# A change to a kernel

A Trainium2 kernel in raw Bass for eight cores. Each change is traced through the code before it is run; then its result is given, and at the end why.

## The inputs

From the reference program:

~~~python
D_MODEL = 1024
BATCH = 8
SEQ = 2048
DEPTH = 1
EPS = 1e-6
MLA_HEADS = 8
MLA_NOPE = 64
MLA_ROPE = 32
MLA_VDIM = 64
MLA_Q_RANK = 384
MLA_KV_RANK = 256
MLA_QK = MLA_NOPE + MLA_ROPE
MLA_WIDTH = MLA_HEADS * MLA_VDIM
ROPE_THETA = 10000.0
Q_BLOCK = 128
GLA_HEADS = 4
GLA_DK = D_MODEL // 2
GLA_DV = D_MODEL
GLA_HK = GLA_DK // GLA_HEADS
GLA_HV = GLA_DV // GLA_HEADS
GLA_GATE_RANK = 16
GLA_GATE_NORM = 16.0
GLA_CHUNK = 64
SPLITS = (MLA_Q_RANK, MLA_KV_RANK, MLA_ROPE, MLA_WIDTH,
          GLA_DK, GLA_DK, GLA_DV, GLA_GATE_RANK, GLA_DV,
          D_MODEL, D_MODEL)
D_IN = sum(SPLITS)
def setup_inputs(seed: int = 0) -> dict:
    key = jax.random.key(seed)
    ks = jax.random.split(key, 20)
    def w(k, shape, fan_in):
        return jax.random.normal(k, shape, jnp.float32) * fan_in ** -0.5
    def gain(k, shape):
        return 1.0 + 0.02 * jax.random.normal(k, shape, jnp.float32)
    x = jax.random.normal(ks[0], (BATCH, SEQ, D_MODEL), jnp.float32)
    positions = (jnp.arange(SEQ, dtype=jnp.int32)[None, :]
                 + jax.random.randint(ks[1], (BATCH, 1), 0, 64, dtype=jnp.int32))
    return {
        'x': x,
        'positions': positions,
        'g_in': gain(ks[2], (DEPTH, D_MODEL)),
        'w_in': w(ks[3], (DEPTH, D_MODEL, D_IN), D_MODEL),
        'g_q': gain(ks[4], (DEPTH, MLA_Q_RANK)),
        'w_uq': w(ks[5], (DEPTH, MLA_Q_RANK, MLA_HEADS * MLA_QK), MLA_Q_RANK),
        'g_kv': gain(ks[6], (DEPTH, MLA_KV_RANK)),
        'w_ukv': w(ks[7], (DEPTH, MLA_KV_RANK, MLA_HEADS * (MLA_NOPE + MLA_VDIM)), MLA_KV_RANK),
        'w_gla_gate': w(ks[8], (DEPTH, GLA_GATE_RANK, GLA_DK), GLA_GATE_RANK),
        'b_gla_gate': 0.01 * jax.random.normal(ks[9], (DEPTH, GLA_DK), jnp.float32),
        'g_gla': gain(ks[10], (DEPTH, GLA_HV)),
        'w_proj_mla': w(ks[11], (DEPTH, MLA_WIDTH, D_MODEL), MLA_WIDTH),
        'w_proj_gla': w(ks[12], (DEPTH, GLA_DV, D_MODEL), GLA_DV),
        'w_out': w(ks[13], (DEPTH, D_MODEL, D_MODEL), D_MODEL),
        'g_final': gain(ks[14], (D_MODEL,)),
    }
~~~

## The kernel

This version passes the check below. Parts that the changes do not touch are left out, as marked.

~~~python
import math
import numpy as np
import concourse.bass as bass
import concourse.mybir as mybir
from concourse.bass_utils import run_bass_kernel_spmd
F32 = mybir.dt.float32
BF16 = mybir.dt.bfloat16
I32 = mybir.dt.int32
AF = mybir.ActivationFunctionType
ALU = mybir.AluOpType
DSZ = {F32: 4, BF16: 2, I32: 4}
S = 2048
D = 1024
NT = 16
NC4 = 4
EPS = 1e-6
DIN = 6320
C_CQ, C_CKV, C_KR, C_ZM, C_QG, C_KG, C_VG, C_ALR, C_ZG, C_GM, C_GG = (
    0, 384, 640, 672, 1184, 1696, 2208, 3232, 3248, 4272, 5296)
NXB = 4
NPT = 3
UNITS = 40
SCALE = 96.0 ** -0.5
TWO_PI = 2 * math.pi
C1 = 6.28125
C2 = TWO_PI - C1
class Arena:
    def __init__(self, nc, nbytes):
        self.t = nc.alloc_sbuf_tensor("arena", [128, nbytes // 4], F32)
        self.nbytes = nbytes
        self.top = 0
        self.views = {F32: self.t}
    def at(self, off, dtype, n):
        sz = DSZ[dtype]
        assert off % 4 == 0 and off + n * sz <= self.nbytes, ("SBUF arena overflow", off, n * sz, self.nbytes)
        if dtype not in self.views:
            self.views[dtype] = self.t.bitcast(dtype)
        return self.views[dtype][:, off // sz: off // sz + n]
    def tile(self, dtype, n, align=64):
        off = (self.top + align - 1) // align * align
        self.top = off + n * DSZ[dtype]
        return self.at(off, dtype, n)
class Banks:
    def __init__(self, nc):
        self.full = [nc.alloc_semaphore(f"bank{b}_full") for b in range(8)]
        self.drained = [nc.alloc_semaphore(f"bank{b}_drained") for b in range(8)]
        self.n_full = [0] * 8
        self.n_drained = [0] * 8
        self.of = {}
    def take(self, key, b, drains=1, fills=1):
        before = self.n_drained[b]
        self.n_full[b] += fills
        self.n_drained[b] += drains
        self.of[key] = (b, self.n_full[b], before, self.n_drained[b])
class Engine:
    def __init__(self, e):
        self.e = e
        self.seen = {}
    def wait_ge(self, sem, value):
        if value > self.seen.get(sem.name, 0):
            self.seen[sem.name] = value
            self.e.wait_ge(sem, value)
BLOCKS = ("qg", "kg", "vg0", "vg1", "zg0", "zg1", "zm", "wpm", "gm0", "gm1", "pg0", "gg0", "pg1", "gg1", "wo0", "wo1")
def r3(ap, a):
    return ap.rearrange("p (a b) -> p a b", a=a)
def k3(dram2d):
    return dram2d.rearrange("(kc p) n -> p kc n", p=128)
PIECES = {"lat": 8, "sm": 8, "X1": 3, "X2": 3, "q": 3, "k": 2, "v": 4, "qg": 8, "kg": 8}
def group(key):
    n = PIECES[key[0]]
    return [("F", key, k) for k in range(n)]
def order_front():
    def quarters(c):
        q0 = group(("lat", c, 0))
        if c > 0:
            q0 += group(("k", 0, c - 1)) + group(("v", 0, c - 1))
        q0 += group(("lat", c, 1)) + [("ones", c, 0)]
        q1 = group(("lat", c, 2)) + [("ones", c, 1)] + group(("lat", c, 3))
        q2 = [("ones", c, 2)] + group(("lat", c, 4)) + [("ones", c, 3)] + group(("sm", c)) + [("ones", c, 4)]
        q3 = group(("q", 0, c)) + group(("X1", c)) + group(("X2", c)) if c < 3 else []
        return [q0, q1, q2, q3]
    beside = {0: [("sin", 1)], 1: [("rtr", 0, 0), ("rtr", 0, 1)],
              2: [("rtr", 1, 0), ("rtr", 1, 1), ("rtr", 2, 0), ("rtr", 2, 1)], 3: [("rtr", 3, 0), ("rtr", 3, 1)]}
    out = [("xs", 0), ("xn", 0), ("xs", 1), ("sin", 0)]
    for t in range(NT):
        if t + 1 < NT:
            out.append(("xn", t + 1))
        out += [("xt", t), ("xc", t)]
        out += quarters(t // 4 - 1)[t % 4] if t >= 4 else beside[t]
        if t + 2 < NT:
            out.append(("xs", t + 2))
    for part in quarters(3):
        out += part
    return out
def attention_units():
    return [(p, c, hh, k) for p in range(4) for c in range(NC4) for hh in range(2) for k in range(2 * c + 2)]
N_QKG = (6, 7, 7, 12)
def order_attention():
    units = attention_units()
    qkg = [(w, l, c) for c in range(NC4) for l in range(4) for w in ("qg", "kg")]
    out = []
    fill, done, cost, total = [], 0, 0.0, 1.0
    def weight(u):
        p, c, hh, k = units[u]
        return 0.6 + 0.6 if k == 2 * c + 1 else 1.0
    ends = [v for v, (p, c, hh, k) in enumerate(units) if k == 2 * c + 1]
    for u in range(len(units) + 5):
        if u < len(units):
            if u % UNITS == 0:
                p = u // UNITS
                groups = []
                if p == 0:
                    groups += [("X1", 3), ("X2", 3), ("q", 0, 3), ("k", 0, 3), ("v", 0, 3)]
                mine = [qkg.pop(0) for _ in range(N_QKG[p])]
                if p + 1 < 4:
                    for c in range(NC4):
                        groups += [("q", p + 1, c), mine.pop(0), ("k", p + 1, c), ("v", p + 1, c)]
                groups += mine
                out += fill[done:]
                fill, done, cost = [f for g in groups for f in group(g)], 0, 0.0
                total = sum(weight(v) for v in range(u, u + UNITS))
            out.append(("S", u))
        if u - 3 in ends:
            out.append(("rcp", ends.index(u - 3)))
        if 2 <= u < len(units) + 2:
            out.append(("PV", u - 2))
        if u - 4 in ends:
            out.append(("scale", ends.index(u - 4)))
        if u < len(units):
            cost += weight(u)
            until = min(len(fill), int(math.ceil(len(fill) * cost / total)))
            out += fill[done:until]
            done = until
    return out
def order_gates():
    chains = [(c, l) for c in range(NC4) for l in range(4)]
    out = []
    for i in range(2 * NT):
        out.append(("vg", i // 2, i % 2))
        if i % 2 == 0:
            j = i // 2
            out += [("gate",) + chains[j], ("gexp",) + chains[j], ("gln",) + chains[j], ("scan",) + chains[j]]
            if j > 0:
                out += [("gexps",) + chains[j - 1], ("gmul",) + chains[j - 1]]
    out += [("gexps",) + chains[-1], ("gmul",) + chains[-1]]
    return out
def order_gla():
    zg = [("zg", m, c) for c in range(NC4) for m in range(8)]
# ... lines 149 to 152 left out
    for i in range(2 * NT + 3):
        if done < len(groups):
            out.append(groups[done])
            done += 1
        if i + 1 < 2 * NT - 2:
            out.append(("kst", i + 1))
        if i < 2 * NT:
            out.append(("st0", i))
        if 0 <= i - 1 < 2 * NT:
            out.append(("st1", i - 1))
        if 0 <= i - 2 < 2 * NT:
            out.append(("st2a", i - 2))
        if 0 <= i - 3 < 2 * NT:
            out.append(("st2b", i - 3))
    return out + groups[done:]
def order_merge():
    return [(which, m, c) for which in ("ym", "yg") for m in range(8) for c in range(NC4)]
def build_program():
    nc = bass.Bass("TRN2", target_bir_lowering=False)
    def din(name, shape, dt=F32):
        return nc.dram_tensor(name, shape, dt, kind="ExternalInput").ap()
# ... lines 174 to 178 left out
    wsm_d = din("w_small", [128, 8 * 128])
    wblk_d = din("w_blocks", [len(BLOCKS) * 128, 4096])
    gq_d = din("g_q", [128, 3])
    wuq_d = din("w_uq", [128, 3 * 768])
    gkv_d = din("g_kv", [128, 2])
    wukv_d = din("w_ukv", [128, 2 * 1024])
    wgg_d = din("w_gla_gate", [16, 512])
    bgg_d = din("b_gla_gate", [128, 4])
    ggla_d = din("g_gla", [128, 2])
    gfin_d = din("g_final", [1, D])
    out_d = nc.dram_tensor("out", [S, D], F32, kind="ExternalOutput").ap()
    A = Arena(nc, 212736)
    psum = nc.alloc_psum_tensor("psum", [128, 4096], F32)
    psum_b = psum.bitcast(BF16)
    B = Banks(nc)
    def bank(i):
        return psum[:, i * 512:(i + 1) * 512]
    def bank2(i):
        return r3(psum[:, i * 512:(i + 2) * 512], 2)
    def bank_b(i):
        return psum_b[:, i * 1024:(i + 1) * 1024]
    hT = r3(A.tile(BF16, 8 * S), 8)
    slots = [A.tile(BF16, 4096) for _ in range(4)]
    off_oT = (A.top + 63) // 64 * 64
    oT = r3(A.tile(BF16, 4 * S), 4)
    junk = A.tile(BF16, D)
    ident_b = A.tile(BF16, 128)
    ident_f = A.tile(F32, 128)
    ones_b = A.tile(BF16, 128)
    maskb = A.tile(BF16, 128)
    mask01 = A.tile(BF16, 128)
    eps_t = A.tile(F32, 1)
    half_t = A.tile(F32, 1)
    mhalf = A.tile(F32, 2)
    lnq_t = A.tile(F32, 1)
    sign_t = A.tile(F32, 1)
    gq_t = A.tile(F32, 3)
    gkv_t = A.tile(F32, 2)
    ggl_t = A.tile(F32, 2)
    nbg_t = A.tile(F32, 4)
    dec = r3(A.tile(F32, 4 * NT), 4)
    posi = A.tile(I32, NT)
    posf = A.tile(F32, NT)
    freqrow = A.tile(F32, 16)
    st0 = A.tile(F32, 3 * NT)
    ss4 = [A.tile(F32, 6) for _ in range(2)]
    iota_i = junk.bitcast(I32)[:, 0:128]
    base = (A.top + 63) // 64 * 64
    o_Q, o_V, o_PT, o_rc, o_K = 0, 16384, 28672, 34816, 38912
    o_cq, o_ckv, o_QR, o_wuq, o_wukv, o_qg, o_kg, o_end = 55296, 67584, 75776, 83968, 88576, 92672, 109056, 125440
    assert base + o_end <= A.nbytes, (base + o_end, A.nbytes)
    def at(off, dtype, n):
        return A.at(base + off, dtype, n)
    Qall = r3(at(o_Q, BF16, 4 * S), 4)
    alr = at(o_Q, F32, S)[96:128, :]
    wga = at(o_Q + 8192, F32, 512)[96:128, :]
    V = [r3(at(o_V + 6144 * i, BF16, NT * 192), NT) for i in range(2)]
    PT = [r3(at(o_PT + 2048 * i, BF16, 1024), 2) for i in range(NPT)]
    rc = [at(o_rc + 2048 * i, F32, 512) for i in range(2)]
    Kall = r3(at(o_K, BF16, 4 * S), 4)
    cqT = r3(at(o_cq, BF16, 3 * S), 3)
    ckvT = r3(at(o_ckv, BF16, 2 * S), 2)
    QR = [at(o_QR + 4096 * i, BF16, S) for i in range(2)]
    wuq = r3(at(o_wuq, BF16, 3 * 768), 3)
    wukv = r3(at(o_wukv, BF16, 2 * 1024), 2)
    qgT = r3(at(o_qg, BF16, 4 * S), 4)
    kgT = r3(at(o_kg, BF16, 4 * S), 4)
    cosT = A.at(off_oT, F32, S)
    sinT = A.at(off_oT + 8192, F32, S)
    rep = [at(o_Q + 8192, F32, S), at(o_K + 8192, F32, S)]
    ang = [at(o_QR + 2048 * i, F32, 512) for i in range(4)]
    ang_i = [at(o_QR + 2048 * i, I32, 512) for i in range(4)]
    sq = [at(o_V + 6144 + 1024 * i, BF16, 512) for i in range(4)]
    rtmp = [at(o_V + 10240 + 2048 * i, F32, 512) for i in range(4)]
    krope = at(o_rc, BF16, S)
    krt = [slots[i].bitcast(F32)[:, 1536:2048] for i in range(2)]
    xs = [at(o_qg + 4096 * i, F32, D) for i in range(NXB)]
    xn = [at(o_kg + 2048 * i, BF16, D) for i in range(2)]
    gin_bc = at(o_kg + 4096, F32, D)
    ropet = [at(o_kg + 8192 + 2048 * i, F32, 512) for i in range(4)]
    gA = [at(o_K + 2048 * i, F32, 512) for i in range(2)]
    gB = [at(o_K + 4096 + 2048 * i, F32, 512) for i in range(2)]
    gC = [at(o_K + 8192 + 2048 * i, F32, 512) for i in range(2)]
# ... lines 262 to 264 left out
    zu = [at(o_K + 1024 * i, BF16, 512) for i in range(3)]
    vg = r3(at(o_cq, BF16, NT * 1024), NT)
    Sbf = [[r3(at(o_wukv + 2048 * p + 1024 * i, BF16, 512), 2) for i in range(2)] for p in range(2)]
    zgT = r3(at(0, BF16, 8 * S), 8)
    Sst = [r3(at(32768 + 2048 * p, F32, 512), 2) for p in range(2)]
    AmT = [r3(at(36864 + 512 * i, BF16, 256), 2) for i in range(2)]
    kstT = [r3(at(37888 + 512 * i, BF16, 256), 2) for i in range(2)]
    ogn = [junk[:, 512 * i:512 * (i + 1)] for i in range(2)]
    mT = r3(at(o_qg, BF16, 8 * S), 8)
    woutb = r3(at(o_K, BF16, 8 * D), 2)
    yt = [at(32768 + 2048 * i, F32, 512) for i in range(2)]
    yu = [at(36864 + 1024 * i, BF16, 512) for i in range(2)]
    xf = [at(o_cq + 4096 * i, F32, D) for i in range(NXB)]
    oout = [at(o_cq + 16384 + 4096 * i, F32, D) for i in range(2)]
    gfin_bc = at(o_cq + 24576, F32, D)
    slots.append(at(o_cq + 28672, BF16, 4096))
    fst = st0
    UN = attention_units()
    FRONT, ATTN, GATES, GLA, MERGE = order_front(), order_attention(), order_gates(), order_gla(), order_merge()
    NU = len(UN)
    ENDS = [u for u, (p, c, hh, k) in enumerate(UN) if k == 2 * c + 1]
    def unit_n0(u):
        p, c, hh, k = UN[u]
        return 256 if k == 2 * c + 1 else 0
    def block_of(u):
        p, c, hh, k = UN[u]
        return (p * NC4 + c) * 2 + hh
    def block_ends(u):
        p, c, hh, k = UN[u]
        return k == 2 * c + 1
    n_misc = 0
    for st in FRONT + ATTN:
        if st[0] == "xt":
            B.take(st, 2)
        elif st[0] == "rtr":
            B.take(st, n_misc % 2)
            n_misc += 1
        elif st[0] == "ones" and st[2] in (0, 3):
            B.take(("norm",) + (st[1], (2, 4)[st[2] // 3]), n_misc % 2)
            n_misc += 1
        elif st[0] == "F" and st[2] == 0:
            if st[1][0] == "lat":
                B.take(st[1], 3 + st[1][2])
            else:
                B.take(st[1], n_misc % 2)
                n_misc += 1
        elif st[0] == "S":
            B.take(st, 2 + 2 * (st[1] % 2))
        elif st[0] == "PV" and block_ends(st[1]):
            n = block_of(st[1])
            B.take(("O", n), 6 + n % 2, fills=0)
    evac = {}
    for st in GATES:
        if st[0] == "vg":
            B.take(st, len(evac) % 3)
            evac[st] = ("dve", "act")[len(evac) % 2]
        elif st[0] == "gate":
            B.take(st, 3 + (st[1] * 4 + st[2]) % 4)
    n_z = 0
    for st in GLA:
        if st[0] in ("zg", "zm"):
# ... lines 326 to 337 left out
    for n, st in enumerate(MERGE):
# ... lines 339 to 343 left out
    sem = nc.alloc_semaphore
# ... lines 345 to 349 left out
    W = {}
    def load(name, slot, after, kcn=8):
        n_loads[slot] += 1
        i = BLOCKS.index(name)
        W[name] = (slot, n_loads[slot], r3(slots[slot], kcn), slots[slot], wblk_d[i * 128:(i + 1) * 128, :], after)
    load("qg", 2, None)
# ... lines 356 to 359 left out
    load("zg1", 3, ("kg", 3, 3))
    load("zm", 0, ("vg", NT - 1, 0))
    load("wpm", 1, ("vg", NT - 1, 1), 4)
    load("gm0", 2, ("zg", 3, 3))
    load("gm1", 3, ("zg", 7, 3))
    load("pg0", 4, None)
    load("gg0", 0, ("zm", 3, 3))
    load("pg1", 1, ("y", "ym", 7, 3))
    load("gg1", 2, ("g", "ym", 3, 3))
    wcq = [r3(slots[0][:, 1024 * j:1024 * (j + 1)], 8) for j in range(3)]
    wckv = r3(slots[1][:, 0:2048], 8)
    wsm = r3(slots[1][:, 2048:3072], 8)
    g_const, v_const, g_vones, g_gcon = sem("g_const"), sem("v_const"), sem("g_vones"), sem("g_gcon")
    d_xs = [sem(f"d_xs{i}") for i in range(NXB)]
    d_gin, d_pos, d_small = sem("d_gin"), sem("d_pos"), sem("d_small")
    a_xss, g_xms, g_xrs, v_xn = sem("a_xss"), sem("g_xms"), sem("g_xrs"), sem("v_xn")
    v_ang, a_sin = sem("v_ang"), sem("a_sin")
    a_sq, p_ones, a_lln, a_lrs = sem("a_sq"), sem("p_ones"), sem("a_lln"), sem("a_lrs")
    v_w = sem("v_w")
    v_kr1, v_kr, v_qr = sem("v_kr1"), sem("v_kr"), sem("v_qr")
    d_k0 = [sem(f"d_k0_{c}") for c in range(NC4)]
    d_q0 = [sem(f"d_q0_{c}") for c in range(NC4)]
    d_k1 = sem("d_k1")
    d_q = [None] + [sem(f"d_q{p}") for p in range(1, 4)]
    p_pv, a_rln, a_rc = sem("p_pv"), sem("a_rln"), sem("a_rc")
    d_wga, d_gla = sem("d_wga"), sem("d_gla")
    a_gexp, a_gln, v_scan, a_dec, a_gB, a_gC = (
        sem("a_gexp"), sem("a_gln"), sem("v_scan"), sem("a_dec"), sem("a_gB"), sem("a_gC"))
    v_qmul, v_kmul = sem("v_qmul"), sem("v_kmul")
    v_kst, a_sbf, a_oss, g_oms, g_ors = sem("v_kst"), sem("a_sbf"), sem("a_oss"), sem("g_oms"), sem("g_ors")
    v_zm, g_wg, v_yu, v_mT = sem("v_zm"), sem("g_wg"), sem("v_yu"), sem("v_mT")
    d_gfin = sem("d_gfin")
    d_wout = [sem("d_wout0"), sem("d_wout1")]
    d_xf = [sem(f"d_xf{i}") for i in range(NXB)]
    a_fss, a_fln, a_frs, v_oo = sem("a_fss"), sem("a_fln"), sem("a_frs"), sem("v_oo")
    d_out = [sem("d_out0"), sem("d_out1")]
    def full(key):
        b, n, _, _ = B.of[key]
        return B.full[b], n
    def drained(key):
        b, _, _, after = B.of[key]
        return B.drained[b], after
    LAST_O = [("O", 30), ("O", 31)]
    LAST_OT = ("ot", 2 * NT - 1)
    def sp_program(engine):
        e = Engine(engine)
        def load_x(t):
            engine.dma_start(out=xs[t % NXB], in_=x_d[t * 128:(t + 1) * 128, :]).then_inc(d_xs[t % NXB], 16)
        engine.dma_start(out=posi, in_=pos_d).then_inc(d_pos, 16)
        load_x(0)
        engine.dma_start(out=gin_bc, in_=gin_d.to_broadcast([128, D])).then_inc(d_gin, 16)
        for t in range(1, NXB):
            load_x(t)
        engine.dma_start(out=gq_t, in_=gq_d).then_inc(d_small, 16)
        engine.dma_start(out=gkv_t, in_=gkv_d).then_inc(d_small, 16)
# ... lines 415 to 417 left out
        for c in range(NC4):
            sl = slice(c * 512, (c + 1) * 512)
            e.wait_ge(v_kr, c + 1)
            for hf in range(2):
                engine.dma_start(out=Kall[64 + 16 * hf:80 + 16 * hf, 0:2, sl], in_=krope[32 * hf:32 * hf + 16, sl].unsqueeze(1).to_broadcast([16, 2, 512])).then_inc(d_k0[c], 16)
            if c < 3:
                e.wait_ge(v_qr, 2 * c + 2)
                for h in range(2):
                    for hf in range(2):
                        engine.dma_start(out=Qall[64 + 16 * hf:80 + 16 * hf, h, sl], in_=QR[hf][16 * h:16 * h + 16, sl]).then_inc(d_q0[c], 16)
        e.wait_ge(*full(("rtr", 3, 0)))
        e.wait_ge(*full(("rtr", 3, 1)))
        for hf in range(2):
            engine.dma_start(out=Kall[64 + 16 * hf:80 + 16 * hf, 2:4, :], in_=krope[32 * hf:32 * hf + 16, :].unsqueeze(1).to_broadcast([16, 2, S])).then_inc(d_k1, 16)
        e.wait_ge(v_qr, 8)
        sl = slice(3 * 512, 4 * 512)
        for h in range(2):
            for hf in range(2):
                engine.dma_start(out=Qall[64 + 16 * hf:80 + 16 * hf, h, sl], in_=QR[hf][16 * h:16 * h + 16, sl]).then_inc(d_q0[3], 16)
        e.wait_ge(g_gcon, 1)
        engine.dma_start(out=wga[16:32, :], in_=wgg_d).then_inc(d_wga, 16)
        engine.dma_start(out=nbg_t, in_=bgg_d).then_inc(d_gla, 16)
        engine.dma_start(out=ggl_t, in_=ggla_d).then_inc(d_gla, 16)
        for p in range(1, 4):
            if p >= 2:
                e.wait_ge(p_pv, UNITS * (p - 1))
            for h in range(2 * p, 2 * p + 2):
                for hf in range(2):
                    engine.dma_start(out=Qall[64 + 16 * hf:80 + 16 * hf, h % 4, :], in_=QR[hf][16 * h:16 * h + 16, :]).then_inc(d_q[p], 16)
        e.wait_ge(*drained(LAST_OT))
        engine.dma_start(out=gfin_bc, in_=gfin_d.to_broadcast([128, D])).then_inc(d_gfin, 16)
        for t in range(NXB):
            engine.dma_start(out=xf[t], in_=x_d[t * 128:(t + 1) * 128, :]).then_inc(d_xf[t], 16)
# ... lines 451 to 463 left out
    def pool_program(engine):
        e = Engine(engine)
        TT = engine.tensor_tensor
        def load_slot(name):
            slot, _, _, dst, src, after = W[name]
            if after is not None:
                e.wait_ge(*full(after))
            engine.dma_start(out=dst, in_=src).then_inc(d_slot[slot], 16)
        engine.iota(iota_i, [[1, 128]], base=0, channel_multiplier=-1).then_inc(g_const, 1)
        for j in range(16):
            fj = float(np.float32(10000.0) ** np.float32(-j / 16.0))
# ... lines 475 to 485 left out
        for st in FRONT:
# ... lines 487 to 495 left out
            elif st[0] == "xs":
# ... lines 497 to 500 left out
                e.wait_ge(g_xms, t + 1)
                TT(out=rs, in0=ms, in1=mhalf[:, 0:1], op=ALU.pow).then_inc(g_xrs, 1)
        e.wait_ge(v_kr, 4)
        e.wait_ge(*full(("norm", 3, 4)))
# ... lines 505 to 515 left out
        engine.tensor_scalar(out=nbg_t, in0=nbg_t, scalar1=-1.0, scalar2=None, op0=ALU.mult).then_inc(g_gcon, 1)
        load_slot("zg0")
        load_slot("zg1")
        e.wait_ge(p_pv, NU)
        engine.memset(rmask, 1.0).then_inc(g_gcon, 1)
        e.wait_ge(g_gcon, 3)
# ... lines 522 to 524 left out
        for u in range(2 * NT):
# ... lines 526 to 530 left out
            e.wait_ge(g_oms, u + 1)
            TT(out=ss[:, 4:6], in0=ss[:, 2:4], in1=mhalf[:, 0:2], op=ALU.pow).then_inc(g_ors, 1)
        load_slot("gm1")
        e.wait_ge(*drained(LAST_OT))
        load_slot("pg0")
        load_slot("gg0")
        def gains(name):
            slot, n, w = W[name][0:3]
            e.wait_ge(d_slot[slot], 16 * n)
            for par in range(2):
                half = w.rearrange("p (k two) n -> p k two n", two=2)[:, :, par, :]
                engine.tensor_scalar(out=half, in0=half, scalar1=ggl_t[:, par:par + 1], scalar2=None, op0=ALU.mult).then_inc(g_wg, 1)
# ... lines 543 to 550 left out
    def pe_program(engine):
        e = Engine(engine)
        def bank_free(key):
            b, _, before, _ = B.of[key]
            e.wait_ge(B.drained[b], before)
            return b
        def evacuated(key):
            e.wait_ge(*drained(key))
        def weights(name):
            slot, n, w = W[name][0:3]
            e.wait_ge(d_slot[slot], 16 * n)
            return w
        def last_of(key, mm):
            mm.then_inc(full(key)[0], 1)
        def hT_ready(c):
            for t in range(4 * c, 4 * c + 4):
                evacuated(("xt", t))
# ... lines 568 to 624 left out
        for st in FRONT:
            if st[0] == "rtr":
                _, g, idx = st
                e.wait_ge(v_const, 2)
                e.wait_ge(a_sin, 2 * (g // 2) + idx + 1)
                b = bank_free(st)
# ... lines 631 to 634 left out
            elif st[0] == "xt":
# ... lines 636 to 638 left out
                for kc in range(8):
                    mm = engine.transpose(out=bank_b(b)[:, kc * 128:(kc + 1) * 128], in_=xn[t % 2][:, kc * 128:(kc + 1) * 128], identity=ident_b)
                last_of(st, mm)
            elif st[0] == "F":
# ... lines 643 to 653 left out
                mm.then_inc(B.full[b] if j in (2, 4) else p_ones, 1)
        for st in ATTN:
            if st[0] == "S":
                u = st[1]
                p, c, hh, k2 = UN[u]
                i = (2 * p + hh) % 4
                b = bank_free(st)
                if u < 2:
                    for j in range(3):
                        evacuated(("lat", 3, j))
                evacuated(("q", p, c))
                if p == 0:
                    e.wait_ge(d_q0[c], 64)
                else:
                    e.wait_ge(d_q[p], 64)
                for m in range(2):
                    kt = 2 * k2 + m
                    j = kt - 4 * c
                    n0 = 128 * j if j > 0 else 0
                    evacuated(("k", p, kt // 4))
                    if p == 0:
                        e.wait_ge(d_k0[kt // 4], 32)
                    else:
                        e.wait_ge(d_k1, 32)
                    mm = engine.matmul(bank(b + m)[:, n0:512], lhsT=Kall[0:96, i, kt * 128:(kt + 1) * 128], rhs=Qall[0:96, i, c * 512 + n0:(c + 1) * 512], start=True, stop=(j < 0))
                    if j >= 0:
                        mm = engine.matmul(bank(b + m)[:, n0:n0 + 128], lhsT=ident_b, rhs=maskb, start=False, stop=True)
                last_of(st, mm)
            elif st[0] == "PV":
                u = st[1]
                p, c, hh, k2 = UN[u]
                n = block_of(u)
                evacuated(("S", u))
                e.wait_ge(g_vones, 1 if p % 2 == 0 else 2)
                b = B.of["O", n][0]
                if k2 == 0:
                    bank_free(("O", n))
                for m in range(2):
                    kt = 2 * k2 + m
                    j = kt - 4 * c
                    n0 = 128 * j if j > 0 else 0
                    evacuated(("v", p, kt // 4))
                    mm = engine.matmul(bank(b)[:, n0:512], lhsT=V[p % 2][:, kt, 64 * hh:64 * hh + 128], rhs=PT[u % NPT][:, m, n0:512], start=(kt == 0), stop=(kt == 4 * c + 3))
                mm.then_inc(p_pv, 1)
            elif st[0] == "F":
                piece(st[1], st[2])
        for st in GATES:
            if st[0] == "vg":
                _, t, hp = st
                w = weights(("vg0", "vg1")[hp])
                b = bank_free(st)
                for kc in range(8):
                    mm = engine.matmul(bank(b), lhsT=hT[:, kc, t * 128:(t + 1) * 128], rhs=w[:, kc, :], start=(kc == 0), stop=(kc == 7))
                last_of(st, mm)
            elif st[0] == "gate":
                _, c, l = st
                e.wait_ge(d_wga, 16)
                evacuated(("sm", c))
                b = bank_free(st)
                last_of(st, engine.matmul(bank(b), lhsT=wga[:, l * 128:(l + 1) * 128], rhs=alr[:, c * 512:(c + 1) * 512], start=True, stop=True))
        for st in GLA:
            if st[0] in ("zg", "zm"):
# ... lines 716 to 767 left out
        for st in MERGE:
# ... lines 769 to 797 left out
    def act_program(engine):
        e = Engine(engine)
        def filled(key):
            e.wait_ge(*full(key))
            return B.of[key][0]
        def evacuated(key):
            e.wait_ge(*drained(key))
        e.wait_ge(v_const, 4)
        e.wait_ge(g_const, 23)
        n_sq = 0
        for st in FRONT:
# ... lines 809 to 835 left out
            elif st[0] == "ones" and st[2] in (2, 4):
                _, c, j = st
                b = filled(("norm", c, j))
                i = 0 if j == 2 else 2
                engine.activation(out=rtmp[i], in_=bank(b), func=AF.Ln, scale=1.0 / (384.0 if j == 2 else 256.0), bias=eps_t).then_inc(B.drained[b], 1)
                evacuated(("norm", c, j))
                if c > 0:
                    for jj in range(3) if j == 2 else range(3, 5):
                        evacuated(("lat", c - 1, jj))
                engine.activation(out=rtmp[i + 1], in_=rtmp[i], func=AF.Exp, scale=-0.5).then_inc(a_lrs, 1)
            elif st[0] == "F" and st[1][0] == "q" and st[2] == 2:
                _, p, c = st[1]
# ... lines 848 to 858 left out
        for st in ATTN:
            if st[0] == "S":
# ... lines 861 to 863 left out
                if u >= NPT:
                    e.wait_ge(p_pv, u - NPT + 1)
                elif u == 0:
                    for j in range(5):
                        evacuated(("lat", 3, j))
                engine.activation(out=PT[u % NPT][:, :, n0:512], in_=bank2(b)[:, :, n0:512], func=AF.Exp, scale=SCALE).then_inc(B.drained[b], 1)
            elif st[0] == "rcp":
                n_o = st[1]
# ... lines 872 to 879 left out
                if n_o >= 2:
                    evacuated(("O", n_o - 2))
                e.wait_ge(p_pv, u + 1)
                engine.activation(out=rc[k][slo:slo + 64, :], in_=bank(b)[slo:slo + 64, :], func=AF.Ln).then_inc(a_rln, 1)
                e.wait_ge(a_rln, n_o + 1)
                engine.activation(out=rc[k][slo:slo + 64, :], in_=rc[k][slo:slo + 64, :], func=AF.Exp, scale=-1.0).then_inc(a_rc, 1)
        e.wait_ge(p_pv, NU)
        e.wait_ge(g_gcon, 2)
        for st in GATES:
# ... lines 889 to 892 left out
            elif st[0] == "gexp":
# ... lines 894 to 896 left out
                if j >= 2:
                    e.wait_ge(a_gC, j - 1)
                engine.activation(out=gA[j % 2], in_=bank(b), func=AF.Exp, scale=-1.0, bias=nbg_t[:, l:l + 1]).then_inc(B.drained[b], 1)
            elif st[0] == "gln":
                _, c, l = st
                j = 4 * c + l
                evacuated(("gate", c, l))
                if j >= 2:
                    e.wait_ge(v_qmul, j - 1)
                engine.activation(out=gB[j % 2], in_=gA[j % 2], func=AF.Ln, bias=1.0, scale=1.0).then_inc(a_gln, 1)
            elif st[0] == "gexps":
                _, c, l = st
                j = 4 * c + l
                e.wait_ge(v_scan, j + 1)
                engine.activation(out=dec[:, l, 4 * c:4 * c + 4], in_=r3(gA[j % 2], 4)[:, :, 127], func=AF.Exp, scale=-1.0 / 16).then_inc(a_dec, 1)
                engine.activation(out=gB[j % 2], in_=gA[j % 2], func=AF.Exp, scale=-1.0 / 16, bias=lnq_t).then_inc(a_gB, 1)
                if j >= 2:
                    e.wait_ge(v_kmul, j - 1)
                engine.activation(out=gC[j % 2], in_=gA[j % 2], func=AF.Exp, scale=1.0 / 16).then_inc(a_gC, 1)
        n_zm = 0
        for st in GLA:
# ... lines 918 to 950 left out
        for n, st in enumerate(MERGE):
            b = filled(("g",) + st)
            engine.activation(out=yt[n % 2], in_=bank(b), func=AF.Tanh, scale=0.5).then_inc(B.drained[b], 1)
        for t in range(NT):
            ss, ln, rs = (fst[:, 3 * t + k:3 * t + k + 1] for k in range(3))
            evacuated(("f", t, 0))
            eps = eps_t
            if t == NT - 1:
                engine.activation(out=junk[:, 0:512], in_=xf[t % NXB][:, 0:512], func=AF.Square, accum_out=ss).then_inc(a_fss, 1)
                e.wait_ge(a_fss, t + 1)
                eps = half_t
                engine.activation(out=eps, in_=ss, func=AF.Identity, scale=1.0 / D, bias=eps_t).then_inc(a_fln, 1)
                evacuated(("f", t, 1))
                e.wait_ge(a_fln, t + 1)
                engine.activation(out=junk[:, 512:1024], in_=xf[t % NXB][:, 512:1024], func=AF.Square, accum_out=ss).then_inc(a_fss, 1)
            else:
                evacuated(("f", t, 1))
                engine.activation(out=junk, in_=xf[t % NXB], func=AF.Square, accum_out=ss).then_inc(a_fss, 1)
            last = t // (NT - 1)
            e.wait_ge(a_fss, t + 1 + last)
            engine.activation(out=ln, in_=ss, func=AF.Ln, scale=1.0 / D, bias=eps).then_inc(a_fln, 1)
            e.wait_ge(a_fln, t + 1 + last)
            engine.activation(out=rs, in_=ln, func=AF.Exp, scale=-0.5).then_inc(a_frs, 1)
    def dve_program(engine):
        e = Engine(engine)
        def filled(key):
            e.wait_ge(*full(key))
            return B.of[key][0]
        def evacuated(key):
            e.wait_ge(*drained(key))
        TT, TS, STT, CP = engine.tensor_tensor, engine.tensor_scalar, engine.scalar_tensor_tensor, engine.tensor_copy
        e.wait_ge(g_const, 1)
        TS(out=ident_f, in0=iota_i, scalar1=0, scalar2=None, op0=ALU.is_equal).then_inc(v_const, 1)
        e.wait_ge(v_const, 1)
        CP(out=ident_b, in_=ident_f).then_inc(v_const, 1)
        TS(out=maskb, in0=iota_i, scalar1=0, scalar2=-30000.0, op0=ALU.is_lt, op1=ALU.mult).then_inc(v_const, 1)
        TS(out=mask01, in0=iota_i, scalar1=0, scalar2=None, op0=ALU.is_ge).then_inc(v_const, 1)
        e.wait_ge(g_const, 17)
        e.wait_ge(d_pos, 16)
        CP(out=posf, in_=posi).then_inc(v_ang, 1)
        e.wait_ge(v_ang, 1)
        TT(out=r3(ang[0][:, 0:256], NT), in0=posf.unsqueeze(2).to_broadcast([128, NT, 16]), in1=freqrow.unsqueeze(1).to_broadcast([128, NT, 16]), op=ALU.mult).then_inc(v_ang, 1)
        e.wait_ge(v_ang, 2)
        TS(out=ang[0][:, 256:512], in0=ang[0][:, 0:256], scalar1=math.pi / 2, scalar2=None, op0=ALU.add).then_inc(v_ang, 1)
        e.wait_ge(v_ang, 3)
        TS(out=ang_i[2], in0=ang[0], scalar1=1.0 / TWO_PI, scalar2=None, op0=ALU.mult).then_inc(v_ang, 1)
        e.wait_ge(v_ang, 4)
        CP(out=ang[3], in_=ang_i[2]).then_inc(v_ang, 1)
        e.wait_ge(v_ang, 5)
        STT(out=ang[1], in0=ang[3], scalar=-C1, in1=ang[0], op0=ALU.mult, op1=ALU.add).then_inc(v_ang, 1)
        e.wait_ge(v_ang, 6)
        STT(out=ang[0], in0=ang[3], scalar=-C2, in1=ang[1], op0=ALU.mult, op1=ALU.add).then_inc(v_ang, 1)
        e.wait_ge(v_ang, 7)
        TS(out=ang[2], in0=ang[0], scalar1=math.pi, scalar2=-TWO_PI, op0=ALU.is_gt, op1=ALU.mult)
        TS(out=ang[3], in0=ang[0], scalar1=-math.pi, scalar2=TWO_PI, op0=ALU.is_lt, op1=ALU.mult).then_inc(v_ang, 1)
        e.wait_ge(v_ang, 8)
        TT(out=ang[1], in0=ang[0], in1=ang[2], op=ALU.add).then_inc(v_ang, 1)
        e.wait_ge(v_ang, 9)
        TT(out=ang[0], in0=ang[1], in1=ang[3], op=ALU.add).then_inc(v_ang, 1)
        e.wait_ge(v_ang, 10)
        TS(out=ang[1], in0=ang[0], scalar1=math.pi, scalar2=-math.pi, op0=ALU.min, op1=ALU.max).then_inc(v_ang, 1)
        def piece_done(key):
            kind = key[0]
            if kind == "X2":
                c = key[1]
                sl = slice(c * 512, (c + 1) * 512)
                for idx in range(2):
                    evacuated(("rtr", c, idx))
                if c > 0:
                    e.wait_ge(v_qr, 2 * c)
                b = filled(("X1", c))
                TT(out=ropet[0], in0=bank(b), in1=cosT[:, sl], op=ALU.mult)
                TT(out=ropet[3], in0=bank(b), in1=sinT[:, sl], op=ALU.mult).then_inc(B.drained[b], 1)
                b = filled(("X2", c))
                TT(out=ropet[1], in0=bank(b), in1=sinT[:, sl], op=ALU.mult)
                TT(out=ropet[2], in0=bank(b), in1=cosT[:, sl], op=ALU.mult).then_inc(B.drained[b], 1)
                evacuated(("X1", c))
                evacuated(("X2", c))
                TT(out=QR[0][:, sl], in0=ropet[0], in1=ropet[1], op=ALU.subtract).then_inc(v_qr, 1)
                TT(out=QR[1][:, sl], in0=ropet[2], in1=ropet[3], op=ALU.add).then_inc(v_qr, 1)
            elif kind in ("q", "k"):
                _, p, c = key
                sl = slice(c * 512, (c + 1) * 512)
                if p >= 2:
                    e.wait_ge(p_pv, UNITS * (p - 1))
                dst = Qall if kind == "q" else Kall
                i = 2 * (p % 2)
                b = filled(key)
                CP(out=dst[0:64, i, sl], in_=bank(b)[0:64, :])
                CP(out=dst[0:64, i + 1, sl], in_=bank(b)[64:128, :]).then_inc(B.drained[b], 1)
            elif kind == "v":
                _, p, c = key
                e.wait_ge(g_vones, 1 + p % 2)
                if p >= 2:
                    e.wait_ge(p_pv, UNITS * (p - 1))
                b = filled(key)
                dst = V[p % 2][:, 4 * c:4 * c + 4, :].rearrange("p t (s e) -> p t s e", s=3)[:, :, 0:3:2, :]
                CP(out=dst, in_=bank(b).rearrange("p (t s e) -> p t s e", t=4, s=2)).then_inc(B.drained[b], 1)
            elif kind in ("qg", "kg"):
                _, l, c = key
                b = filled(key)
                dst = qgT if kind == "qg" else kgT
                CP(out=dst[:, l, c * 512:(c + 1) * 512], in_=bank(b)).then_inc(B.drained[b], 1)
        for st in FRONT:
# ... lines 1055 to 1058 left out
            elif st[0] == "xn":
# ... lines 1060 to 1065 left out
                STT(out=xn[t % 2], in0=xs[t % NXB], scalar=rs, in1=gin_bc, op0=ALU.mult, op1=ALU.mult).then_inc(v_xn, 1)
            elif st[0] == "ones" and st[2] in (2, 4):
                _, c, j = st
                if (c, j) == (0, 2):
                    e.wait_ge(d_small, 32)
                    e.wait_ge(d_wuq, 16)
                    for k in range(3):
                        TS(out=wuq[:, k, :], in0=wuq[:, k, :], scalar1=gq_t[:, k:k + 1], scalar2=None, op0=ALU.mult).then_inc(v_w, 1)
                    e.wait_ge(d_wukv, 16)
                    for k in range(2):
                        TS(out=wukv[:, k, :], in0=wukv[:, k, :], scalar1=gkv_t[:, k:k + 1], scalar2=None, op0=ALU.mult).then_inc(v_w, 1)
                e.wait_ge(a_lrs, 2 * c + (1 if j == 2 else 2))
                for jj in range(3) if j == 2 else range(3, 5):
                    dst = (cqT[:, jj, :] if jj < 3 else ckvT[:, jj - 3, :])[:, c * 512:(c + 1) * 512]
                    b = filled(("lat", c, jj))
                    TT(out=dst, in0=bank(b), in1=rtmp[1 if j == 2 else 3], op=ALU.mult).then_inc(B.drained[b], 1)
            elif st[0] == "F" and st[2] == PIECES[st[1][0]] - 1:
                key = st[1]
                if key[0] in ("lat", "q", "v"):
                    pass
                elif key[0] == "sm":
                    c = key[1]
                    sl = slice(c * 512, (c + 1) * 512)
                    b = filled(key)
                    if c > 0:
                        e.wait_ge(v_kr, c)
                    for idx in range(2):
                        evacuated(("rtr", c, idx))
                    CP(out=alr[:, sl], in_=bank(b)[0:32, :])
                    TT(out=krt[0][0:48, :], in0=bank(b)[0:48, :], in1=cosT[0:48, sl], op=ALU.mult).then_inc(v_kr1, 1)
                    TT(out=krt[1][0:48, :], in0=bank(b)[64:112, :], in1=sinT[64:112, sl], op=ALU.mult).then_inc(B.drained[b], 1)
                    e.wait_ge(v_kr1, c + 1)
                    evacuated(key)
                    STT(out=krope[0:48, sl], in0=krt[1][0:48, :], scalar=sign_t[0:48, :], in1=krt[0][0:48, :], op0=ALU.mult, op1=ALU.add).then_inc(v_kr, 1)
                else:
                    piece_done(key)
        for st in ATTN:
            if st[0] == "scale":
                n_o = st[1]
                p, c, hh, k2 = UN[ENDS[n_o]]
                vlo, slo = (0, 64) if hh == 0 else (64, 0)
                b = B.of["O", n_o][0]
                e.wait_ge(a_rc, n_o + 1)
                TT(out=oT[vlo:vlo + 64, p, c * 512:(c + 1) * 512], in0=bank(b)[vlo:vlo + 64, :], in1=rc[n_o % 2][slo:slo + 64, :], op=ALU.mult).then_inc(B.drained[b], 1)
            elif st[0] == "F" and st[2] == PIECES[st[1][0]] - 1:
                piece_done(st[1])
        e.wait_ge(g_gcon, 4)
        for st in GATES:
            if st[0] == "vg" and evac[st] == "dve":
                _, t, hp = st
                b = filled(st)
                CP(out=vg[:, t, hp * 512:(hp + 1) * 512], in_=bank(b)).then_inc(B.drained[b], 1)
            elif st[0] == "scan":
                _, c, l = st
                j = 4 * c + l
                e.wait_ge(a_gln, j + 1)
                engine.tensor_tensor_scan(out=gA[j % 2], data0=rmask, data1=gB[j % 2], initial=0.0, op0=ALU.mult, op1=ALU.add).then_inc(v_scan, 1)
            elif st[0] == "gmul":
                _, c, l = st
                j = 4 * c + l
                sl = slice(c * 512, (c + 1) * 512)
                e.wait_ge(a_gB, j + 1)
                evacuated(("qg", l, c))
                TT(out=qgT[:, l, sl], in0=qgT[:, l, sl], in1=gB[j % 2], op=ALU.mult).then_inc(v_qmul, 1)
                e.wait_ge(a_gC, j + 1)
                evacuated(("kg", l, c))
                TT(out=kgT[:, l, sl], in0=kgT[:, l, sl], in1=gC[j % 2], op=ALU.mult).then_inc(v_kmul, 1)
        n_zm = 0
        for st in GLA:
            if st[0] == "zm":
                _, m, c = st
                evacuated(st)
                sl = oT[:, m, c * 512:(c + 1) * 512]
                TT(out=sl, in0=sl, in1=zu[n_zm % 3], op=ALU.mult).then_inc(v_zm, 1)
                n_zm += 1
            elif st[0] == "kst":
# ... lines 1142 to 1146 left out
                if u >= 2:
                    filled(("kt", u - 2))
                TT(out=kstT[u % 2], in0=kgT[:, 2 * p:2 * p + 2, tb], in1=dec[:, 2 * p:2 * p + 2, t:t + 1].to_broadcast([128, 2, 128]), op=ALU.mult).then_inc(v_kst, 1)
            elif st[0] == "st0":
                u = st[1]
                b = filled(("A", u))
                if u >= 2:
                    filled(("o", u - 2))
                TT(out=AmT[u % 2], in0=r3(bank(b)[:, 0:256], 2), in1=mask01.unsqueeze(1).to_broadcast([128, 2, 128]), op=ALU.mult).then_inc(B.drained[b], 1)
            elif st[0] == "st1":
                u = st[1]
# ... lines 1158 to 1170 left out
            elif st[0] == "st2a":
# ... lines 1172 to 1174 left out
                if u >= 2:
                    filled(("ot", u - 2))
                TT(out=r3(ogn[u % 2], 2), in0=r3(bank(b), 2), in1=ss4[u % 2][:, 4:6].unsqueeze(2).to_broadcast([128, 2, 256]), op=ALU.mult).then_inc(B.drained[b], 1)
            elif st[0] == "st2b":
                u = st[1]
# ... lines 1180 to 1184 left out
                zsl = zgT[:, 4 * p:4 * p + 4, tb]
                TT(out=zsl, in0=r3(bank_b(b)[:, 0:512], 4), in1=zsl, op=ALU.mult).then_inc(B.drained[b], 1)
        for n, st in enumerate(MERGE):
            which, m, c = st
# ... lines 1189 to 1193 left out
            else:
                STT(out=yu[n % 2], in0=yt[n % 2], scalar=1.0, in1=bank(b), op0=ALU.add, op1=ALU.mult).then_inc(B.drained[b], 1)
                evacuated(("y",) + st)
                evacuated(("y", "ym", m, c))
                TT(out=mT[:, m, sl], in0=mT[:, m, sl], in1=yu[n % 2], op=ALU.add).then_inc(v_mT, 1)
        e.wait_ge(d_gfin, 16)
        for t in range(NT + 1):
# ... lines 1201 to 1220 left out
_NC_CACHE = {}
# ... lines 1222 to 1237 left out
    def rows(w):
        k, n = w.shape
        return np.ascontiguousarray(w.reshape(k // 128, 128, n).transpose(1, 0, 2).reshape(128, k // 128 * n))
# ... lines 1241 to 1268 left out
~~~

## The check

Each version is built for the chip and then run in the instruction-level simulator with its race detector on. The run must end, and the outputs must be finite and agree with the reference within bounds. A version can fail by a data race, a semaphore race, a deadlock, NaN or inf, wrong values, a read of memory that it has not written, or a refusal by the build. The simulator fills memory that was never written with NaN and refuses most reads of bytes that still belong to an earlier tile. The race detector takes semaphore waits and drains, with what follows from them, as order. Queue order serves between TensorE's matmuls and transposes, except in the row-tile case below; on another engine it does not order a compute instruction's write after an earlier compute instruction's read, whatever the distance. It also counts as data races, when nothing orders them, two engines on one PSUM bank and 32-partition quadrant, reads included; two matmuls from different row tiles of one tiling mode into one bank and quadrant; and two Pool instructions in which different Q7 cores both read or both write the same 16 partitions, the cores being counted from each operand's start partition. A wait on an engine's compute instruction covers its earlier compute instructions. Most reads of SBUF or PSUM bytes last written under another tensor's name are refused, padding included.

## Change 1, to the kernel above

~~~diff
--- before.py
+++ after.py
@@ -120,6 +120,8 @@
                 fill, done, cost = [f for g in groups for f in group(g)], 0, 0.0
                 total = sum(weight(v) for v in range(u, u + UNITS))
             out.append(("S", u))
+        if 1 <= u < len(units) + 1 and units[u - 1][3] >= 2 * units[u - 1][1]:
+            out.append(("mask", u - 1))
         if u - 3 in ends:
             out.append(("rcp", ends.index(u - 3)))
         if 2 <= u < len(units) + 2:
@@ -205,7 +207,7 @@
     ident_b = A.tile(BF16, 128)
     ident_f = A.tile(F32, 128)
     ones_b = A.tile(BF16, 128)
-    maskb = A.tile(BF16, 128)
+    keepb = A.tile(BF16, 128)
     mask01 = A.tile(BF16, 128)
     eps_t = A.tile(F32, 1)
     half_t = A.tile(F32, 1)
@@ -234,6 +236,7 @@
     wga = at(o_Q + 8192, F32, 512)[96:128, :]
     V = [r3(at(o_V + 6144 * i, BF16, NT * 192), NT) for i in range(2)]
     PT = [r3(at(o_PT + 2048 * i, BF16, 1024), 2) for i in range(NPT)]
+    PTd = [{n0: r3(at(o_PT + 2048 * i + 2 * n0, BF16, 1280), 2)[:, :, 0:128] for n0 in (0, 256)} for i in range(NPT)]
     rc = [at(o_rc + 2048 * i, F32, 512) for i in range(2)]
     Kall = r3(at(o_K, BF16, 4 * S), 4)
     cqT = r3(at(o_cq, BF16, 3 * S), 3)
@@ -286,6 +289,10 @@
     def unit_n0(u):
         p, c, hh, k = UN[u]
         return 256 if k == 2 * c + 1 else 0
+    def on_diagonal(u):
+        p, c, hh, k = UN[u]
+        return k >= 2 * c
+    MASKS = [u for u in range(NU) if on_diagonal(u)]
     def block_of(u):
         p, c, hh, k = UN[u]
         return (p * NC4 + c) * 2 + hh
@@ -381,7 +388,7 @@
     d_q0 = [sem(f"d_q0_{c}") for c in range(NC4)]
     d_k1 = sem("d_k1")
     d_q = [None] + [sem(f"d_q{p}") for p in range(1, 4)]
-    p_pv, a_rln, a_rc = sem("p_pv"), sem("a_rln"), sem("a_rc")
+    p_pv, v_mask, a_rln, a_rc = sem("p_pv"), sem("v_mask"), sem("a_rln"), sem("a_rc")
     d_wga, d_gla = sem("d_wga"), sem("d_gla")
     a_gexp, a_gln, v_scan, a_dec, a_gB, a_gC = (
         sem("a_gexp"), sem("a_gln"), sem("v_scan"), sem("a_dec"), sem("a_gB"), sem("a_gC"))
@@ -675,15 +682,16 @@
                         e.wait_ge(d_k0[kt // 4], 32)
                     else:
                         e.wait_ge(d_k1, 32)
-                    mm = engine.matmul(bank(b + m)[:, n0:512], lhsT=Kall[0:96, i, kt * 128:(kt + 1) * 128], rhs=Qall[0:96, i, c * 512 + n0:(c + 1) * 512], start=True, stop=(j < 0))
-                    if j >= 0:
-                        mm = engine.matmul(bank(b + m)[:, n0:n0 + 128], lhsT=ident_b, rhs=maskb, start=False, stop=True)
+                    mm = engine.matmul(bank(b + m)[:, n0:512], lhsT=Kall[0:96, i, kt * 128:(kt + 1) * 128], rhs=Qall[0:96, i, c * 512 + n0:(c + 1) * 512], start=True, stop=True)
                 last_of(st, mm)
             elif st[0] == "PV":
                 u = st[1]
                 p, c, hh, k2 = UN[u]
                 n = block_of(u)
-                evacuated(("S", u))
+                if on_diagonal(u):
+                    e.wait_ge(v_mask, MASKS.index(u) + 1)
+                else:
+                    evacuated(("S", u))
                 e.wait_ge(g_vones, 1 if p % 2 == 0 else 2)
                 b = B.of["O", n][0]
                 if k2 == 0:
@@ -983,7 +991,7 @@
         TS(out=ident_f, in0=iota_i, scalar1=0, scalar2=None, op0=ALU.is_equal).then_inc(v_const, 1)
         e.wait_ge(v_const, 1)
         CP(out=ident_b, in_=ident_f).then_inc(v_const, 1)
-        TS(out=maskb, in0=iota_i, scalar1=0, scalar2=-30000.0, op0=ALU.is_lt, op1=ALU.mult).then_inc(v_const, 1)
+        TS(out=keepb, in0=iota_i, scalar1=0, scalar2=3e38, op0=ALU.is_ge, op1=ALU.mult).then_inc(v_const, 1)
         TS(out=mask01, in0=iota_i, scalar1=0, scalar2=None, op0=ALU.is_ge).then_inc(v_const, 1)
         e.wait_ge(g_const, 17)
         e.wait_ge(d_pos, 16)
@@ -1100,7 +1108,11 @@
                 else:
                     piece_done(key)
         for st in ATTN:
-            if st[0] == "scale":
+            if st[0] == "mask":
+                u = st[1]
+                evacuated(("S", u))
+                TT(out=PTd[u % NPT][unit_n0(u)], in0=PTd[u % NPT][unit_n0(u)], in1=keepb.unsqueeze(1).to_broadcast([128, 2, 128]), op=ALU.min).then_inc(v_mask, 1)
+            elif st[0] == "scale":
                 n_o = st[1]
                 p, c, hh, k2 = UN[ENDS[n_o]]
                 vlo, slo = (0, 64) if hh == 0 else (64, 0)
~~~

### Trace

1. The diff, hunk by hunk.
   - `order_attention` emits `("mask", u-1)` after `("S", u)` for units with k >= 2c.
   - `maskb` is renamed `keepb`, with the same shape and the same place in the arena.
   - `PTd` adds strided views over the three `PT` slots.
   - `on_diagonal` and `MASKS` are new Python tables.
   - Semaphore `v_mask` is new.
   - PE: the second matmul into banks b and b+1 (`ident_b` times `maskb`) is removed, and `stop` becomes True. A diagonal `PV` waits on `v_mask` instead of the drained semaphore of `S`.
   - DVE: `keepb` is filled with `is_ge` times 3e38, and each mask step runs an in-place `min` on `PTd`, incrementing `v_mask`.

2. Order and count of mask steps. `units[u - 1][3] >= 2 * units[u - 1][1]` compares k with 2c, as `on_diagonal` does. Each (p, c, hh) block has two such units, k = 2c and k = 2c+1, so there are 4·4·2·2 = 64. Units 0, 1, 2, 3 (c = 0) are all diagonal, giving `MASKS` indices 0 to 3. Units 4 to 7 are block c = 1, hh = 0, with 6 and 7 diagonal, giving indices 4 and 5. The last, u = 159, is emitted at iteration 160, which `u < len(units) + 1` admits. DVE meets the masks in ascending u, so the n-th increment belongs to `MASKS[n-1]`. One engine alone increments `v_mask`, and the count ends at 64.

3. Do the views hit the diagonal blocks? A `PT` slot is [128, 2, 512] bf16, 2048 bytes. `PTd` starts at `2 * n0` bytes and spans 1280 elements, so r3 gives a step of 640, cut to 0:128.
   - k = 2c: n0 = 0. Row m = 0 covers elements 0 to 127 (j = 0, column 0). Row m = 1 starts at 640 = 512 + 128, which is j = 1, column 128.
   - k = 2c+1: n0 = 256. The rows start at 256 (j = 2) and 896 = 512 + 384 (j = 3).

   These are the columns that the removed matmul covered with `[:, n0:n0 + 128]`. The furthest element used is 1023, the end of the slot, though the uncut view is longer. For slot 2 that uncut view ends at o_PT + 4096 + 512 + 2560 = o_PT + 7168, well inside the arena, and the slice is what the instruction accesses.

4. Mask values. `iota_i` is column minus partition. Partitions are keys and columns are queries, so `is_ge` 0 keeps q >= k. `keepb` is 3e38 or 0. bf16 has fp32's exponent range, so could 3e38 round to infinity? Its largest finite value is about 3.39e38, so it stays finite. `min(exp, 3e38)` leaves kept entries and `min(exp, 0)` gives 0, since exp is not negative. The old additive -30000 also ended at 0 after exp. Unmasked future scores are ordinary dot products scaled by 96^-0.5, far from overflow.

5. Bytes read before written. ACT writes `PT[u % NPT][:, :, n0:512]` with the unit's n0, 0 or 256. The mask reads columns n0 to n0+127 for m = 0 and n0+128 to n0+255 for m = 1, both inside that range and both fresh from the score matmul. ACT also exponentiates bank b+1 columns n0 to n0+127, where this unit's matmul wrote nothing; these hold earlier bank contents: for u = 0 bank 3 and for u = 1 bank 5, filled by `lat` with 512 columns. Those results lie outside both `PTd` and the `PV` slice, which begins at column n0+128 for m = 1. So nothing stale reaches the sum.

6. Ordering around a slot. Is exp(u) before the mask, and the mask before `PV`? DVE runs `evacuated(("S", u))`, an ACT completion, before its `min`. PE runs `e.wait_ge(v_mask, MASKS.index(u) + 1)`. For the part of `PT` that DVE does not rewrite, the chain exp, mask, `PV` still orders it. On reuse, ACT for unit u waits `p_pv` >= u-2, so PV(u-3) is complete, and that followed mask(u-3). For u = 3: `p_pv` >= 1 means PV(0), which needed `v_mask` 1.

7. The Trainium skill's VectorE page warns that the drain between its operations does not make a same-engine read-after-write safe. `keepb` is written and read on DVE, so where is the semaphore? ACT starts with `e.wait_ge(v_const, 4)`, and the four increments remain (`ident_f`, `ident_b`, `keepb`, `mask01`). Every mask waits for an exp on ACT, so `keepb` is ordered through ACT. The in-place operands have identical patterns, so no overlap hazard arises.

8. Waits lost on PE. Does removing `evacuated(("S", u))` expose a score bank? S(u+2) uses the same pair and runs `bank_free`, waiting for the exp of S(u). For u = 2 and u = 0 that is banks 2 and 3. Off-diagonal `PV` keeps its wait. `last_of` still increments on the second score matmul; the PSUM page of the Trainium skill states that matmuls complete in program order, so bank b is covered as well. Each score matmul now stands alone with start and stop True, one bank each.

9. Can DVE now block in a cycle? Mask(u-1) at iteration u needs exp(u-1), which needs PV(u-4), issued at iteration u-2, which needs mask(u-4) at iteration u-3. All are earlier entries. The tight place is a pass boundary. At iteration 40 the list is S40, mask39, PV38, then fill. That pass has 92 pieces over total 41.6, so ceil(2.21) = 3 come at once, completing ("q", 2, 0). Its DVE copy waits `p_pv` >= 40, meaning PV39, issued by PE at iteration 41. PV39 needs mask39, which precedes the copy on DVE. PE reaches PV39 through S41, which needs only exp39 and pieces already evacuated. ACT's exp39 needs PV36. The order closes. Iteration 80 repeats it with mask79 before ("q", 3, 0).

10. Scale against O banks. PV at a block's first unit f waits for scale(n-2). The intervening block has at least 2 units, so that scale is at iteration f+1 or earlier, while PV(f) is at f+2. A mask ahead of it on DVE, at most mask(f), needs PV(f-3), at iteration f-1. No loop forms.

11. Other consumers. The printed `ATTN` branches test "S", "PV", "rcp", "scale" or "F", and the bank planning loop ignores "mask", so bank numbering is unchanged. The `min` operands are SBUF bf16 starting at partition 0; the broadcast dimension is a step of 0. Piece bodies are left out, but the diff does not alter them. Later overlays of `PT` (`zgT`, `Sst`) come after `p_pv` reaches `NU`, hence after all masks.

12. Weighing. The riskiest access is the in-place DVE `min` on a slot shared with ACT and PE; DVE's `evacuated(("S", u))` and PE's `e.wait_ge(v_mask, MASKS.index(u) + 1)` together with ACT's `p_pv` wait close it. The placement of mask39 before the waiting q copy prevents a deadlock. No fault stands, and the forecast is a pass.

Verdict before the run: it passes the check (chance of passing: 92 in 100).

### Result

The version passed the check. It also gave the right result on a Trainium2 chip.

## Why change 1 passed

A near version deadlocked:

~~~text
DeadlockException: Deadlock detected!
simulate(): machine quiescent with 5 timeline(s) still parked — deadlock:
  Core 0: PE waits for DVE, DVE waits for PE.
  Core 0: PE is stuck at I-975 (EventSemaphore, just before kernel.py:704): v_mask (Sem166) is 15 and must be >= 16. DVE I-6804 (TensorTensor, kernel.py:1114) would add 1, but comes 5 instructions after I-6799, where DVE is stuck; 48 more instructions would add to it.
  Core 0: DVE is stuck at I-6799 (EventSemaphore, just before kernel.py:1047): p_pv (Sem165) is 39 and must be >= 40. PE I-977 (Matmult, kernel.py:704) would add 1, but comes 2 instructions after I-975, where PE is stuck; 120 more instructions would add to it.
[cut]
~~~

From that version to this one:

~~~diff
--- before.py
+++ after.py
@@ -121,6 +121,6 @@
                 total = sum(weight(v) for v in range(u, u + UNITS))
             out.append(("S", u))
-        if 2 <= u < len(units) + 2 and units[u - 2][3] >= 2 * units[u - 2][1]:
-            out.append(("mask", u - 2))
+        if 1 <= u < len(units) + 1 and units[u - 1][3] >= 2 * units[u - 1][1]:
+            out.append(("mask", u - 1))
         if u - 3 in ends:
             out.append(("rcp", ends.index(u - 3)))
~~~

The easiest place to break is the point where one attention pass ends and the next begins. At iteration 40 the list ends with a fill of all three pieces of `("q", 2, 0)`. Its DVE copy runs `e.wait_ge(p_pv, UNITS * (p - 1))`, that is 40, which `PV` 39 alone brings. Since this change, `PV` 39 waits for `v_mask` to reach 16, and the sixteenth mask is that of unit 39.

DVE takes its work in list order, so this mask must stand before the copy. `out.append(("mask", u - 1))` puts it in iteration 40, right after `("S", 40)` and ahead of the fill.

The near version wrote `u - 2`, which puts mask 39 in iteration 41, behind the copy. Its message fits exactly. PE is stuck with `v_mask` 15, needing 16; DVE is stuck with `p_pv` 39, needing 40; the missing TensorTensor I-6804 comes 5 instructions after the stuck I-6799, and the missing Matmult I-977 comes 2 after I-975. The deciding rule comes from the code and the message: the mask sits behind a wait on DVE that its own consumer must satisfy.

The values hold too: `PTd` covers columns 0, 128, 256 and 384 onward, 128 wide, and `min` with 0 clears the future keys.

The trace in hindsight. The forecast was right. Step 9 decided it, naming the pass boundary, mask 39 and the q copy. Its numbers recount: 4·17 + 24 = 92 pieces, 32·1.0 + 8·1.2 = 41.6, and 92/41.6 rounds up to 3.



The result settles the doubts of steps 4 and 5: the clipped values are right, and the stale columns that ACT exponentiates do not reach the sum. The pass also agrees with the slot ordering of step 6 and the `keepb` ordering of step 7; on the chip one right result is evidence for those orders, not proof. Step 11 noted the left-out piece bodies without resting on them.

To carry over. When a new step on an in-order engine feeds another engine's work, check that it is queued ahead of every wait on that same engine which the consumer must satisfy, above all at the boundary where buffers are reused.
